# A change to a kernel

A Trainium2 kernel in Tile for eight cores. Each change is traced through the code before it is run; then its result is given, and at the end why.

## The inputs

From the reference program:

~~~python
D_MODEL = 1024
BATCH = 1
SEQ = 256
DEPTH = 2
CHUNK = 64
N_A_LAYERS = max(1, DEPTH // 2)
N_B_LAYERS = DEPTH - N_A_LAYERS
GLA_HEADS = 4
GLA_DK = D_MODEL // 2 // GLA_HEADS
GLA_DV = D_MODEL // GLA_HEADS
GLA_GATE_RANK = 16
GLA_GATE_TAU = 16.0
GLA_HK = GLA_HEADS * GLA_DK
GLA_HV = GLA_HEADS * GLA_DV
GLA_IN = 2 * GLA_HK + 2 * GLA_HV + GLA_GATE_RANK
DIFF_HEADS = 8
DIFF_DH = D_MODEL // (2 * DIFF_HEADS)
DIFF_DV = 2 * DIFF_DH
DIFF_QK = DIFF_HEADS * DIFF_DH
Q_BLOCK = 128
REL_BUCKETS = 32
REL_MAX_DIST = 128
MOE_GROUPS = 4
MOE_EXPERTS_PER_GROUP = 4
MOE_EXPERTS = MOE_GROUPS * MOE_EXPERTS_PER_GROUP
MOE_TOPK = 2
MOE_FF = D_MODEL // 2
DEEPNORM_ALPHA = (2.0 * DEPTH) ** 0.25
DEEPNORM_BETA = (8.0 * DEPTH) ** -0.25
LN_EPS = 1e-5
NEG_INF = -1e30
kernel_name = 'hybrid_gla_diffattn_hmoe_yoco'
_drawn_inputs = setup_float32
def setup_float32(seed: int = 0) -> dict:
    key = jax.random.key(0)
    ks = jax.random.split(key, 24)
    def nrm(k, shape, scale):
        return jax.random.normal(k, shape, jnp.float32) * scale
    D = D_MODEL
    return {
        'x': nrm(ks[0], (BATCH, SEQ, D), 1.0),
        'a_w_in': nrm(ks[1], (N_A_LAYERS, D, GLA_IN), D ** -0.5),
        'a_w_gate2': nrm(ks[2], (N_A_LAYERS, GLA_GATE_RANK, GLA_HK), GLA_GATE_RANK ** -0.5),
        'a_b_gate': nrm(ks[3], (N_A_LAYERS, GLA_HK), 0.1),
        'a_g_norm': 1.0 + nrm(ks[4], (N_A_LAYERS, GLA_HV), 0.02),
        'a_w_out': nrm(ks[5], (N_A_LAYERS, GLA_HV, D), GLA_HV ** -0.5 * DEEPNORM_BETA),
        'kv_w': nrm(ks[6], (D, 2 * DIFF_QK + DIFF_HEADS * DIFF_DV), D ** -0.5),
        'b_w_q': nrm(ks[7], (N_B_LAYERS, D, 2 * DIFF_QK), D ** -0.5),
        'b_lam_q1': nrm(ks[8], (N_B_LAYERS, DIFF_DH), 0.1),
        'b_lam_k1': nrm(ks[9], (N_B_LAYERS, DIFF_DH), 0.1),
        'b_lam_q2': nrm(ks[10], (N_B_LAYERS, DIFF_DH), 0.1),
        'b_lam_k2': nrm(ks[11], (N_B_LAYERS, DIFF_DH), 0.1),
        'b_g_sub': 1.0 + nrm(ks[12], (N_B_LAYERS, DIFF_DV), 0.02),
        'b_w_out': nrm(ks[13], (N_B_LAYERS, DIFF_HEADS * DIFF_DV, D), (DIFF_HEADS * DIFF_DV) ** -0.5 * DEEPNORM_BETA),
        'rel_table': nrm(ks[14], (REL_BUCKETS, DIFF_HEADS), 0.2),
        'moe_w_group': nrm(ks[15], (DEPTH, D, MOE_GROUPS), D ** -0.5),
        'moe_b_group': nrm(ks[16], (DEPTH, MOE_GROUPS), 0.01),
        'moe_w_router': nrm(ks[17], (DEPTH, D, MOE_EXPERTS), D ** -0.5),
        'moe_b_router': nrm(ks[18], (DEPTH, MOE_GROUPS, MOE_EXPERTS_PER_GROUP), 0.01),
        'moe_w_gate': nrm(ks[19], (DEPTH, MOE_EXPERTS, D, MOE_FF), D ** -0.5),
        'moe_w_up': nrm(ks[20], (DEPTH, MOE_EXPERTS, D, MOE_FF), D ** -0.5),
        'moe_w_down': nrm(ks[21], (DEPTH, MOE_EXPERTS, MOE_FF, D), MOE_FF ** -0.5 * DEEPNORM_BETA),
        'ln_g': 1.0 + nrm(ks[22], (DEPTH, 2, D), 0.02),
        'ln_b': nrm(ks[23], (DEPTH, 2, D), 0.02),
    }
def setup_float32(seed=0):
    import zlib
    import numpy as np
    out = dict(_drawn_inputs(seed))
    spreads = {}
    factors = {'a_b_gate': 4.601,
     'a_g_norm': 7.799,
     'b_lam_k1': 8.0,
     'b_lam_q2': 8.0,
     'b_g_sub': 8.0,
     'moe_b_group': 7.457,
     'moe_b_router': 7.872}
    for name, (base, spread) in spreads.items():
        noise = np.random.default_rng([zlib.crc32(name.encode()), seed]).standard_normal(out[name].shape)
        drawn = base * np.exp(spread * noise) if base else spread * noise
        out[name] = jnp.asarray(drawn.astype(out[name].dtype))
    for name, factor in factors.items():
        out[name] = (out[name] * factor).astype(out[name].dtype)
    return out
def setup_inputs():
    return {k: jnp.asarray(v).astype(jnp.bfloat16) for k, v in setup_float32(0).items()}
~~~

## The kernel

This version passes the check below. Parts that the changes do not touch are left out, as marked.

~~~python
import math
import numpy as np
import concourse.bass as bass
from concourse import mybir
BF = mybir.dt.bfloat16
F32 = mybir.dt.float32
I32 = mybir.dt.int32
ALU = mybir.AluOpType
ACT = mybir.ActivationFunctionType
AX = mybir.AxisListType
G = [list(range(8))]
R8 = ("core_a", "core_b", "hbm")
R4 = ("core_a", "core_b")
ALPHA = 4.0 ** 0.25
EPS = 1e-5
LAMBDA_INIT = 0.8 - 0.6 * math.exp(-0.3)
CAPS = (64, 96)
def input_shard_spec():
    return {
        "a_w_gate2": (None, None, R4),
        "a_b_gate": (None, R4),
        "a_g_norm": (None, R8),
        "a_w_out": (None, R8, None),
        "b_w_out": (None, R8, None),
        "rel_table": (None, R8),
        "moe_w_gate": (None, R8, None, None),
        "moe_w_up": (None, R8, None, None),
        "moe_w_down": (None, R8, None, None),
    }
def rel_bucket_of(rel):
    n = abs(rel)
    base = 16 if rel > 0 else 0
    if n < 8:
        return base + n
    large = 8
    for i, edge in enumerate(BUCKET_EDGES):
        if n >= edge:
            large = 9 + i
    return base + min(large, 15)
BUCKET_EDGES = (12, 16, 23, 32, 46, 64, 91)
C_ID, C_TRI, C_PRE, C_PM, C_U, C_CH, C_END = 0, 128, 256, 384, 512, 576, 578
B_E, B_SJ, B_END = 0, 384, 512
def token_key(p):
    return (p // 64) * 16 + p % 16
def pair_key(p):
    return (p // 32) * 16 + p % 16
def row_block():
    p = np.arange(128)
    rows = np.tile(np.concatenate([p, token_key(p), pair_key(p)])[None, :], (128, 1))
    cols = np.stack([p, p // 64 * 64, ((p // 16) % 4) * 32 + token_key(p), p % 16, p % 16 + 16, p // 64, token_key(p), pair_key(p)], 1)
    return np.concatenate([rows, cols], 1).astype(np.float32)
def short_block():
    c = np.zeros((32, B_END), np.float32)
    for idx in range(383):
        c[rel_bucket_of(idx - 255), B_E + idx] = 1.0
    p = np.arange(128)
    c[(p // 16) % 4, B_SJ + p] = 1.0
    return c
def kernel(tc, ins, outs):
# ... lines 60 to 69 left out
    with ExitStack() as es:
        sb = es.enter_context(tc.sbuf_pool(name="sb", bufs=1))
        wk_ = es.enter_context(tc.sbuf_pool(name="wk", bufs=2))
        ps = es.enter_context(tc.psum_pool(name="ps", bufs=7))
        pz = es.enter_context(tc.psum_pool(name="pz", bufs=1))
        dr = es.enter_context(tc.tile_pool(name="dr", bufs=1, space=bass.MemoryType.DRAM))
        def bank(dt=F32, cols=512):
            return ps.tile([128, cols], dt, name="bank", tag="bank")
        def T(name, shape, dt=BF):
            return sb.tile(shape, dt, name=name)
        def dma(after=None, **kw):
            d = tc.keep_in_program_order(nc.sync.dma_start(**kw))
            for g in after or ():
                tc.add_manual_dep(d.ins, g.ins.name, sync_dep)
            return d
# ... lines 85 to 92 left out
        def load_rw(l, put):
            for part, n in enumerate(("moe_w_group", "moe_w_router")):
                put(out=rwp[part][:, l], in_=ins[n][l].rearrange("(j c h) e -> c j (h e)", j=4, h=2))
        load_rw(0, nc.scalar.dma_start)
        sel = T("sel", [128, 128], F32)
        col = row[:, 0:128]
        def cmp(dst, src, k, op, mul=None):
            nc.vector.tensor_scalar(dst, src, sca[:, k:k + 1], mul, op0=op, **({} if mul is None else dict(op1=ALU.mult)))
        cmp(cst[:, C_ID:C_ID + 128], col, 0, ALU.is_equal)
# ... lines 102 to 147 left out
        def moe_pieces(l):
            out_ = []
            for e in range(2):
                for dst, n in ((ewg[l][e], "moe_w_gate"), (ewu[l][e], "moe_w_up")):
                    src = ins[n][l, e].rearrange("(k p) f -> p k f", p=128)
                    for h in range(2):
                        out_.append((dst[:, h * 4:(h + 1) * 4, :], src[:, h * 4:(h + 1) * 4, :]))
            for h in range(2):
                for e in range(2):
                    src = ins["moe_w_down"][l, e].rearrange("(k p) f -> p k f", p=128)
                    out_.append((ewd[l][e][:, :, h * 512:(h + 1) * 512], src[:, :, h * 512:(h + 1) * 512]))
            return out_
        pieces = [moe_pieces(l) for l in range(2)]
        def split(l, at, k):
            dst, src = pieces[l][at]
            pieces[l][at:at + 1] = [(dst[:, :k], src[:, :k]), (dst[:, k:], src[:, k:])]
        split(0, 6, 1)
        def load_pieces(l, n, after=None):
            for _ in range(n):
                dst, src = pieces[l].pop(0)
                dma(after, out=dst, in_=src)
        wqk = T("wqk", [128, 8, 4, 64])
        wav = T("wav", [128, 8, 128])
        kvw = ins["kv_w"][:, :].rearrange("(k p) f -> p k f", p=128)
        qw = ins["b_w_q"][0].rearrange("(k p) f -> p k f", p=128)
        def load_attn_qk(after=None):
            for i, (src, base) in enumerate(((qw, 0), (qw, 512), (kvw, 0), (kvw, 512))):
                dma(after, out=wqk[:, :, i, :], in_=src[:, :, bass.ds(pid_s * 64 + base, 64)])
        def load_attn_v(after=None):
            dma(after, out=wo[1][:], in_=ins["b_w_out"][0])
            dma(after, out=wav[:], in_=kvw[:, :, bass.ds(pid_s * 128 + 1024, 128)])
        load_pieces(0, 3)
        ones_bf = T("ones_bf", [128, 512])
        nc.vector.memset(ones_bf[:], 1.0)
        ones32 = T("ones32", [1, 128], F32)
# ... lines 183 to 187 left out
        copy_rr = [0]
        def evac(dst, src):
            copy_rr[0] ^= 1
            if copy_rr[0]:
                return nc.vector.tensor_copy(dst, src)
            return nc.scalar.copy(dst, src)
        mm = nc.tensor.matmul
        eps_t = T("eps_t", [128, 1], F32)
        nc.vector.memset(eps_t[:], EPS)
        scr = T("scr", [128, 1], F32)
        pinned = tc.keep_in_program_order
        order_dep = mybir.DependencyInfo(mybir.DependencyClass.NoSync, mybir.DependencyReason.DATA)
        def table(f, behind=None):
            a = nc.scalar.activation(scr[:], eps_t[:], f)
            gates["table"] = a
            if behind is None:
                pinned(a)
            else:
                tc.add_manual_dep(a.ins, behind.ins.name, order_dep)
        gates = {}
        def warm(n):
            b = bank()
            for _ in range(n):
                pinned(mm(b[:], lhsT=ones_bf[:, 0:128], rhs=ones_bf[:], start=True, stop=True))
# ... lines 212 to 259 left out
        td = dr.tile([128 * 384], BF, name="td")
        skew = td[127:127 + 128 * 383].rearrange("(p f) -> p f", p=128)
        nc.vector.tensor_tensor(kd[:], kp[:, 0:256], ek[:, 0:256], op=ALU.mult)
        S = T("S", [128, 3, 128], F32)
# ... lines 264 to 291 left out
        def ln_params(hf, put):
            for i, dst in enumerate((lng, lnb)):
                b = bank()
                pinned(mm(b[:], lhsT=sht[0:4, B_SJ:B_SJ + 128], rhs=lnp[:, i, hf * 2:hf * 2 + 2, :], start=True, stop=True))
                pinned(put(dst[:, hf * 2:hf * 2 + 2, :].rearrange("p a f -> p (a f)"), b[:]))
# ... lines 297 to 304 left out
        osq = T("osq", [128, 256])
        pinned(nc.scalar.activation(osq[:], op2[:, 0:256], ACT.Square))
        rstd = T("rstd", [128, 2], F32)
        rsd = T("rsd", [128, 2], F32)
        ybuf = T("ybuf", [128, 2, 1024])
        recv = T("recv", [128, 2, 1024])
        def outproj0():
            b = bank()
            for tt in range(2):
                pinned(mm(b[:, tt:tt + 1], lhsT=osq[:, tt * 128:(tt + 1) * 128], rhs=onesq[:, 0:1], start=True, stop=True))
            pinned(nc.scalar.copy(ssq[:], b[:, 0:2]))
            for t in range(2):
                for hf in range(2):
                    b = bank()
                    pinned(mm(b[:], lhsT=og[:, t * 128:(t + 1) * 128], rhs=wo[0][:, hf * 512:(hf + 1) * 512], start=True, stop=True))
                    dst = ybuf[:, t, hf * 512:(hf + 1) * 512]
                    if hf == 0:
                        v_ = pinned(nc.vector.tensor_copy(dst, b[:]))
                    else:
                        a_ = pinned(nc.scalar.copy(dst, b[:]))
            return v_, a_
# ... lines 326 to 328 left out
        alphaI = T("alphaI", [128, 128], F32)
# ... lines 330 to 336 left out
        def ln_columns():
            b = bank(BF, 1024)
            for l in range(2):
                for i in range(2):
                    for hf in range(2):
                        c = ((l * 2 + i) * 2 + hf) * 4
                        pinned(nc.tensor.transpose(b[:, c:c + 4], lnp[:, i, 2 * l, hf:256:2], ident[0:4, 0:4]))
                        half = slice(hf * 128, (hf + 1) * 128)
                        pinned(nc.tensor.transpose(b[:, 32 + c:36 + c], lnp[:, i, 2 * l, half], ident[0:4, 0:4]))
            pinned(nc.vector.tensor_copy(gbT[:].rearrange("p l i h j -> p (l i h j)"), b[:, 0:32]))
            pinned(nc.vector.tensor_copy(gbE[:].rearrange("p l i h j -> p (l i h j)"), b[:, 32:64]))
        def norm_evac(l, k, dst, src):
            g, b = (gbE[:, l, i, k % 2, k // 2:k // 2 + 1] for i in range(2))
            if k % 2 == 0:
                nc.vector.tensor_scalar(dst, src, g, b, op0=ALU.mult, op1=ALU.add)
            else:
                nc.scalar.activation(dst, src, ACT.Identity, scale=g, bias=b)
        def router_prep(l):
            for part, c0, w in ((0, 0, 4), (1, 4, 16)):
                pinned(nc.scalar.copy(rw[:, l, :, c0:c0 + w], rwp[part][:, l].rearrange("c j (h e) -> c (j h) e", h=2)))
            for hf in range(2):
                pinned(nc.vector.tensor_tensor(
                    rwg[:, l].rearrange("p (j h) e -> p h j e", h=2)[:, hf], rw[:, l].rearrange("p (j h) e -> p h j e", h=2)[:, hf],
                    gbT[:, l, 0, hf].unsqueeze(2).to_broadcast([128, 4, 20]), op=ALU.mult))
        def router_consts(l, b):
            pinned(mm(b[:, 20:40], lhsT=ones_bf[0:1, 0:128], rhs=rb[:, l, :], start=True, stop=False))
            for k in range(8):
                pinned(mm(b[:, 20:40], lhsT=gbT[:, l, 1, k % 2, k // 2:k // 2 + 1].to_broadcast([128, 128]), rhs=rw[:, l, k, :],
                          start=False, stop=(k == 7)))
            for k in range(8):
                pinned(mm(b[:, 0:20], lhsT=nones[:], rhs=rwg[:, l, k, :], start=(k == 0), stop=(k == 7)))
        def router_keep(l, b):
            pinned(nc.vector.tensor_copy(rc[:, l].rearrange("p a e -> p (a e)"), b[:, 0:40]))
        own = T("own", [128, 2, 64])
        nc.gpsimd.memset(own[:], 0.0)
        zero = T("zero", [128, 128])
        nc.gpsimd.memset(zero[:], 0.0)
        hi = float(np.float32(ALPHA).astype(ml_dtypes.bfloat16))
        mine = nc.vector.snap(pid_v * 16)
        for part, v in enumerate((hi, ALPHA - hi)):
            for u in range(2):
                nc.vector.tensor_scalar(own[:, part, u * 48:u * 48 + 16], ident[:, bass.ds(mine, 16)], v, None, op0=ALU.mult)
        def residual_x():
            b = pz.tile([128, 512], F32, name="zb")
            pinned(mm(b[:, 0:256], lhsT=zero[:], rhs=ones_bf[:, 0:256], start=True, stop=False))
            for part in range(2):
                for u in range(2):
                    for g in range(4):
                        c0 = (g % 2) * 512 + u * 256
                        pinned(mm(b[g * 32:(g + 1) * 32, 0:256], lhsT=own[:, part, u * 32:u * 32 + 32],
                                  rhs=x_sb[:, g // 2, c0:c0 + 256], start=False, stop=False, tile_position=(0, g * 32)))
            return b
        def residual(res):
            b = pz.tile([128, 512], F32, name="zb")
            pinned(mm(b[:, 0:256], lhsT=alphaI[:], rhs=res, start=True, stop=False))
            return b
        ROWS = ((0, 0), (0, 1), (1, 0), (1, 1))
        HALVES = ((0, 0), (1, 0), (0, 1), (1, 1))
        def to_owner(b, order, mode=0):
            with tc.collective(replica_groups=G, shared_outs=[recv[:], ssr[:]] if mode else [recv[:]], sems=2 if mode else 1) as cc:
                m = 0
                def small(src):
                    return cc.remote_dma_broadcast_einops(
                        ssr[:], src, remote_sem=cc.sems[1], rearrange="R (S i) t -> S (R i) t", sizes=dict(S=8, i=16))
                if mode == 1:
                    m = small(ssq[:])
                n = 0
                for k, (t, hf) in enumerate(order):
                    cols = slice(hf * 512, (hf + 1) * 512)
                    n += cc.remote_dma_broadcast_einops(
                        recv[:, t, cols], ybuf[:, t, cols], remote_sem=cc.sems[0],
                        rearrange="R (S i) f -> S (R i) f", sizes=dict(S=8, i=16))
                    if mode == 2 and k == 3:
                        m = small(rstd[:])
                if mode:
                    cc.wait_inc(cc.sems[1], m, acquire=[ssr[:]])
                r = ssr
                if mode == 1:
                    q = bank()
                    pinned(mm(q[:, 0:2], lhsT=pair[:], rhs=ssr[:], start=True, stop=True))
                    pinned(nc.scalar.activation(rsd[:], q[:, 0:2], ACT.Sqrt, bias=eps_t[:]))
                    pinned(nc.vector.reciprocal(rstd[:], rsd[:]))
                    r = rstd
                if mode:
                    for t in range(2):
                        pinned(nc.vector.tensor_scalar(cu0[:, t, :], cst[:, C_U:C_U + 64], r[:, t:t + 1], None, op0=ALU.mult))
                if mode == 1:
                    q = bank()
                    router_consts(0, q)
                    router_keep(0, q)
                    ln_params(0, nc.scalar.copy)
                cc.wait_inc(cc.sems[0], n, acquire=[recv[:]])
            for u in range(2):
                for g in range(4):
                    c0 = (g % 2) * 512 + u * 256
                    lhsT = cu0[:, g // 2, u * 32:u * 32 + 32] if mode else cst[:, C_U + u * 32:C_U + u * 32 + 32]
                    mm(b[g * 32:(g + 1) * 32, 0:256], lhsT=lhsT,
                       rhs=recv[:, g // 2, c0:c0 + 256], start=False, stop=(u == 1), tile_position=(0, g * 32))
            return b
        hb = T("hb", [128, 256])
        h32 = T("h32", [128, 256], F32)
        zf = T("zf", [128, 256], F32)
        zu = T("zu", [128, 256], F32)
        zs = T("zs", [128, 256], F32)
        st2 = T("st2", [128, 2], F32)
        lnt = T("lnt", [128, 4], F32)
        def owner_ln(i, b):
            z = b[:, 0:256]
            nc.scalar.activation(zs[:], z, ACT.Square, accum_out=st2[:, 1:2])
            nc.vector.tensor_scalar(zf[:], z, 1.0, 0.0, op0=ALU.mult, op1=ALU.add, accum_out=st2[:, 0:1])
            s = bank()
            mm(s[:, 0:2], lhsT=sel[:], rhs=st2[:], start=True, stop=True)
            if i == 1:
                warm(4)
            nvar, sd, rs = (lnt[:, k:k + 1] for k in range(3))
            mean = s[:, 0:1]
            nc.vector.tensor_scalar(nvar, mean, mean, s[:, 1:2], op0=ALU.mult, op1=ALU.subtract)
            sq = nc.scalar.activation(sd, nvar, ACT.Sqrt, bias=eps_t[:], scale=-1.0)
            gates["sq"] = sq
            if i < 3:
                table(ACT.Exp, sq)
                gates["exp"] = gates["table"]
            nc.vector.scalar_tensor_tensor(zu[:], zf[:], mean, lng[:, i, :], op0=ALU.subtract, op1=ALU.mult)
            nc.vector.reciprocal(rs, sd)
            gates["hb"] = nc.vector.scalar_tensor_tensor(hb[:], zu[:], rs, lnb[:, i, :], op0=ALU.mult, op1=ALU.add)
            if i < 3:
                nc.vector.scalar_tensor_tensor(h32[:], zu[:], rs, lnb[:, i, :], op0=ALU.mult, op1=ALU.add)
        hT = T("hT", [128, 2, 128])
        def transpose_h():
            b = bank(BF, 1024)
            for hf in range(2):
                nc.tensor.transpose(b[:, hf * 128:(hf + 1) * 128], hb[:, hf * 128:(hf + 1) * 128], cst[:, C_PM:C_PM + 128])
            gates["hT"] = pinned(nc.vector.tensor_copy(hT[:].rearrange("p h t -> p (h t)"), b[:, 0:256]))
        hall = T("hall", [128, 2, 1024])
        w2 = T("w2", [128, 2, 2], F32)
        cmb = T("cmb", [32, 16], F32)
        lnt2 = T("lnt2", [32, 4], F32)
        sel32 = T("sel32", [128, 32], F32)
        nc.gpsimd.tensor_copy(sel32[:].rearrange("p (t i) -> p t i", t=2), sel[:].rearrange("p (t j i) -> p t j i", t=2, j=4)[:, :, 0, :])
        zb = T("zb", [128, 256])
        router_out = [None, None]
        def norm_route(l, bz):
            i = 2 * l
            z = bz[:, 0:256]
            gates["zb"] = pinned(nc.vector.tensor_scalar(zb[:], z, 1.0, 0.0, op0=ALU.mult, op1=ALU.add, accum_out=st2[:, 0:1]))
            pinned(nc.scalar.activation(zs[:], z, ACT.Square, accum_out=st2[:, 1:2]))
            bt = bank(BF, 1024)
            for hf in range(2):
                pinned(nc.tensor.transpose(bt[:, hf * 128:(hf + 1) * 128], zb[:, hf:256:2], cst[:, C_PM:C_PM + 128]))
            pinned(nc.vector.tensor_copy(hT[:].rearrange("p h t -> p (h t)"), bt[:, 0:256]))
            s = bank()
            s2 = bank()
            pinned(mm(s2[0:32, 0:2], lhsT=sel32[:], rhs=st2[:], start=True, stop=True))
            pinned(mm(s[:, 0:2], lhsT=sel[:], rhs=st2[:], start=True, stop=True))
            b = bank()
            for j in range(4):
                for hf in range(2):
                    k = j * 2 + hf
                    pinned(mm(b[0:32, 0:20], lhsT=hT[:, hf, j * 32:(j + 1) * 32],
                              rhs=rwg[:, l, k, :], start=(k == 0), stop=(k == 7)))
            nvar, sd, rs = (lnt[:, k:k + 1] for k in range(3))
            mean = s[:, 0:1]
            nv2, sd2, rs2 = (lnt2[:, k:k + 1] for k in range(3))
            mean2 = s2[0:32, 0:1]
            pinned(nc.vector.tensor_scalar(nv2, mean2, mean2, s2[0:32, 1:2], op0=ALU.mult, op1=ALU.subtract))
            pinned(nc.vector.tensor_scalar(nvar, mean, mean, s[:, 1:2], op0=ALU.mult, op1=ALU.subtract))
            pinned(nc.scalar.activation(sd2, nv2, ACT.Sqrt, bias=eps_t[0:32], scale=-1.0))
            sq = pinned(nc.scalar.activation(sd, nvar, ACT.Sqrt, bias=eps_t[:], scale=-1.0))
            table(ACT.Exp, sq)
            u = wk_.tile([32, 20], F32, name="u")
            pinned(nc.vector.scalar_tensor_tensor(u[:], rc[0:32, l, 0], mean2, b[0:32, 0:20], op0=ALU.mult, op1=ALU.add))
            pinned(nc.vector.reciprocal(rs2, sd2))
            lg = wk_.tile([32, 20], F32, name="lg")
            pinned(nc.vector.scalar_tensor_tensor(lg[:], u[:], rs2, rc[0:32, l, 1], op0=ALU.mult, op1=ALU.add))
            pinned(nc.vector.reciprocal(rs, sd))
            gates["hb"] = pinned(nc.vector.tensor_scalar(hb[:], zb[:], mean, rs, op0=ALU.subtract, op1=ALU.mult))
            gm = wk_.tile([32, 8], F32, name="gm")
            ngm, gs, rg, nm, es_, rq = (gm[:, k:k + 1] for k in range(6))
            pinned(nc.vector.tensor_reduce(ngm, lg[:, 0:4], axis=AX.X, op=ALU.max, negate=True))
            with tc.collective(replica_groups=G, shared_outs=[hall[:], w2[:]], sems=2) as cc:
                n = 0
                for t in range(2):
                    n += cc.remote_dma_broadcast_einops(
                        hall[:, t, :], hb[t * 64:(t + 1) * 64, :], remote_sem=cc.sems[0],
                        repeat="R (j i) f -> S (R i) (j f)", sizes=dict(j=4, i=16, f=256))
                ge = wk_.tile([32, 4], F32, name="ge")
                pen = wk_.tile([32, 4], F32, name="pen")
                pinned(nc.vector.tensor_scalar(pen[:], lg[:, 0:4], ngm, 1e30, op0=ALU.add, op1=ALU.mult))
                em = wk_.tile([32, 16], F32, name="em")
                pinned(nc.vector.tensor_tensor(em[:].rearrange("p (g e) -> p g e", g=4), lg[:, 4:20].rearrange("p (g e) -> p g e", g=4),
                                               pen[:].unsqueeze(2).to_broadcast([32, 4, 4]), op=ALU.add))
                pinned(nc.vector.tensor_reduce(nm, em[:], axis=AX.X, op=ALU.max, negate=True))
                m8 = wk_.tile([32, 8], F32, name="m8")
                pinned(nc.vector.max(m8[:], em[:]))
                ex = wk_.tile([32, 16], F32, name="ex")
                router_out[1] = pinned(nc.scalar.activation(ex[:], em[:], ACT.Exp, bias=nm))
                pinned(nc.scalar.activation(ge[:], lg[:, 0:4], ACT.Exp, bias=ngm, accum_out=gs))
                ex2 = wk_.tile([32, 16], F32, name="ex2")
                gates["ex2"] = pinned(nc.vector.scalar_tensor_tensor(ex2[:], em[:], m8[:, 1:2], ex[:], op0=ALU.is_ge, op1=ALU.mult, accum_out=es_))
                pinned(nc.vector.reciprocal(rq, es_))
                pinned(nc.vector.reciprocal(rg, gs))
                gates["cmb"] = router_out[0] = pinned(nc.vector.tensor_scalar(cmb[:], ex2[:], rq, rg, op0=ALU.mult, op1=ALU.mult))
                if l == 0:
                    warm(9)
                else:
                    warm(9)
                m = cc.remote_dma_broadcast_einops(
                    w2[:], cmb[:], remote_sem=cc.sems[1],
                    rearrange="R (t i) (S e) -> S (R i) t e", sizes=dict(S=8, t=2, i=16, e=2))
                pinned(nc.vector.scalar_tensor_tensor(zu[:], z, mean, lng[:, i, :], op0=ALU.subtract, op1=ALU.mult))
                pinned(nc.vector.scalar_tensor_tensor(h32[:], zu[:], rs, lnb[:, i, :], op0=ALU.mult, op1=ALU.add))
                cc.wait_inc(cc.sems[0], n, acquire=[hall[:]])
                cc.wait_inc(cc.sems[1], m, acquire=[w2[:]])
        iota = row[:, 1:97]
        posm = T("posm", [128, 4], F32)
        w2h = T("w2h", [128, 4], F32)
        P_ = T("P_", [128, 2, 2 * 96])
        Pw = T("Pw", [128, 2, 2 * 96])
        PwT = T("PwT", [128, 2, 256])
        xe = xT
        hd = T("hd", [128, 2, 4, 128])
        tg = T("tg", [128, 2, 384], F32)
# ... lines 559 to 564 left out
        def moe_round(l):
            C = CAPS[l]
# ... lines 567 to 570 left out
            for t in range(2):
                pinned(nc.vector.tensor_tensor(Pv[:, t, :].rearrange("p (e s) -> p e s", e=2), it.unsqueeze(1).to_broadcast([128, 2, C]),
                                               posm[:, 2 * t:2 * t + 2].unsqueeze(2).to_broadcast([128, 2, C]), op=ALU.is_equal))
            nc.vector.tensor_scalar(w2h[:], w2[:].rearrange("p t e -> p (t e)"), 0.5, None, op0=ALU.mult)
            for t in range(2):
                nc.gpsimd.tensor_tensor(Pwv[:, t, :].rearrange("p (e s) -> p e s", e=2), Pv[:, t, :].rearrange("p (e s) -> p e s", e=2),
                                        w2h[:, 2 * t:2 * t + 2].unsqueeze(2).to_broadcast([128, 2, C]), op=ALU.mult)
            nc.vector.tensor_reduce(cnt_f[0:1, 0:1], cnt_src[-1][0:1, 4:6], axis=AX.X, op=ALU.max)
            nc.vector.tensor_copy(cnt_i[:], cnt_f[0:1, 0:1])
            kb = 512 // (2 * C)
            for q in range(8 // kb):
                b = bank()
                for kk in range(kb):
                    k = q * kb + kk
                    for t in range(2):
                        mm(b[:, kk * 2 * C:(kk + 1) * 2 * C], lhsT=hall[:, t, k * 128:(k + 1) * 128],
                           rhs=Pv[:, t, :], start=(t == 0), stop=(t == 1))
                for kk in range(kb):
                    norm_evac(l, q * kb + kk, xe[:, q * kb + kk, 0:2 * C], b[:, kk * 2 * C:(kk + 1) * 2 * C])
            for e in range(2):
                gb = []
                for w in (ewg[l][e], ewu[l][e]):
                    b = bank()
                    for m in range(4):
                        for k in range(8):
                            mm(b[:, m * C:(m + 1) * C], lhsT=w[:, k, m * 128:(m + 1) * 128], rhs=xe[:, k, e * C:(e + 1) * C],
                               start=(k == 0), stop=(k == 7))
                    gb.append(b[:, 0:4 * C])
                tgv, tuv = tg[:, e, 0:4 * C], tu[:, e, 0:4 * C]
                nc.scalar.activation(tgv, gb[0], ACT.Tanh, scale=0.5)
                nc.vector.scalar_tensor_tensor(tuv, tgv, 1.0, gb[0], op0=ALU.add, op1=ALU.mult)
                nc.vector.tensor_tensor(hd[:, e, :, 0:C], tuv.rearrange("p (m s) -> p m s", m=4),
# ... lines 603 to 632 left out
            for hf in range(2):
                for t in range(2):
                    b = bank()
                    cols = slice(hf * 512, (hf + 1) * 512)
                    if two:
                        mm(b[:], lhsT=PwT[:, 0, t * 128:(t + 1) * 128], rhs=ye[:, 0, cols], start=True, stop=True)
                    else:
                        for e in range(2):
                            mm(b[:], lhsT=PwT[0:C, e, t * 128:(t + 1) * 128], rhs=ye[0:C, e, cols], start=(e == 0), stop=(e == 1))
                    tail[t] = evac(ybuf[:, t, cols], b[:])
        def moe_dense(l):
            for t in range(2):
                b = bank(BF, 1024)
                for k in range(8):
                    nc.tensor.transpose(b[:, k * 128:(k + 1) * 128], hall[:, t, k * 128:(k + 1) * 128], ident)
                for k in range(8):
                    norm_evac(l, k, xe[:, k, t * 128:(t + 1) * 128], b[:, k * 128:(k + 1) * 128])
            tgd = tg[:].rearrange("p e s -> p (e s)")[:, 0:512]
            tud = tu[:].rearrange("p e s -> p (e s)")[:, 0:512]
            hdd = ye[:, 0, 0:512]
            for t in range(2):
                for e in range(2):
                    gb = []
                    for w in (ewg[l][e], ewu[l][e]):
                        b = bank()
                        for k in range(8):
                            mm(b[:], lhsT=xe[:, k, t * 128:(t + 1) * 128], rhs=w[:, k, :], start=(k == 0), stop=(k == 7))
                        gb.append(b)
                    nc.scalar.activation(tgd, gb[0][:], ACT.Tanh, scale=0.5)
                    nc.vector.scalar_tensor_tensor(tud, tgd, 1.0, gb[0][:], op0=ALU.add, op1=ALU.mult)
                    nc.vector.scalar_tensor_tensor(hdd, tud, w2h[:, 2 * t + e:2 * t + e + 1], gb[1][:], op0=ALU.mult, op1=ALU.mult)
                    b = bank(BF, 1024)
                    for m in range(4):
                        nc.tensor.transpose(b[:, m * 128:(m + 1) * 128], hdd[:, m * 128:(m + 1) * 128], ident)
                    evac(hd[:, e, :, :].rearrange("p m s -> p (m s)"), b[:, 0:512])
                for hf in range(2):
                    b = bank()
                    for e in range(2):
                        for m in range(4):
                            mm(b[:], lhsT=hd[:, e, m, :], rhs=ewd[l][e][:, m, hf * 512:(hf + 1) * 512],
                               start=(e + m == 0), stop=(e + m == 4))
                    evac(hall[:, t, hf * 512:(hf + 1) * 512], b[:])
            nc.gpsimd.tensor_copy(ybuf[:], hall[:])
        def moe(l, loads):
            C = CAPS[l]
            w2f = w2[:].rearrange("p t e -> p (t e)")
            mask = wk_.tile([128, 4], BF, name="mask")
# ... lines 680 to 689 left out
            moe_round(l)
            z = residual(h32[:])
            loads(tuple(tail.values()))
            n = nc.values_load(cnt_i[0:1, 0:1], engines=(mybir.EngineType.PE, mybir.EngineType.DVE, mybir.EngineType.Activation, mybir.EngineType.Pool),
                               min_val=0, max_val=256)
            with tc.If(n > C):
                moe_dense(l)
            nc.scalar.activation(scr[:], ybuf[:, 1, 1023:1024], ACT.Sqrt, bias=eps_t[:], scale=0.0)
            return z
        gs_ = outproj0()
        load_pieces(0, 3, gs_)
        z = residual_x()
        ln_columns()
        router_prep(0)
        to_owner(z, ROWS, 1)
        norm_route(0, z)
        load_pieces(0, 1, (gates["hb"],))
        load_pieces(0, 6, (gates["ex2"],))
        dma(out=td[:].rearrange("(p f) -> p f", p=128), in_=trow[:])
        load_attn_qk()
        for i, n in enumerate(("b_lam_q1", "b_lam_k1", "b_lam_q2", "b_lam_k2")):
            dma(out=lamv[:, i, :], in_=ins[n][:, :])
        dma(out=gsub[:], in_=ins["b_g_sub"][:, :].rearrange("o p -> p o"))
        dma(out=Bt[0:64, 0:192], in_=skew[0:64, 0:192])
        dma(out=Bt[64:128, :], in_=skew[64:128, 0:256])
        def loads0(g):
            load_pieces(1, 1, g)
            load_rw(1, dma)
            load_attn_v(g)
# ... lines 719 to 736 left out
        for t in range(2):
            K = 128 * (t + 1)
# ... lines 739 to 743 left out
        lb = pz.tile([128, 512], F32, name="zb")
# ... lines 745 to 748 left out
        with tc.collective(replica_groups=G, shared_outs=[hTa[:]], sems=1) as cc:
            n = cc.remote_dma_broadcast_einops(hTa[:], hT[:].rearrange("p h t -> p (h t)"), remote_sem=cc.sems[0], repeat="R p f -> S p R f")
            cc.wait_inc(cc.sems[0], n, acquire=[hTa[:]])
        hv = hTa[:].rearrange("p r (h j t i) -> p h j t r i", h=2, t=2, j=4)
        def hblk(k):
            return hv[:, k % 2, k // 2]
# ... lines 755 to 775 left out
        obs = [None, None]
        def heads(t):
            obs[t] = [bank(), bank()]
            for ob in obs[t]:
                for kk in range(t + 1):
                    pinned(mm(ob[:, 0:128], lhsT=va[:, kk, :], rhs=wT[:, t + kk, :], start=(kk == 0), stop=(kk == t)))
        for t in (1, 0):
            for sc in range(2):
                K = 128 * (t + 1)
# ... lines 785 to 788 left out
        for t in (1, 0):
            K = 128 * (t + 1)
            bs = sb_[2 * t:2 * t + 2]
            st = wk_.tile([128, 6], F32, name="st")
            pb = wk_.tile([128, 512], BF, name="pb")
# ... lines 794 to 798 left out
            dg = wk_.tile([128, 2, 128], BF, name="dg")
            nc.vector.tensor_scalar(dg[:, 0, :], ident, st[:, 4:5], None, op0=ALU.mult)
            last_dg = nc.vector.tensor_scalar(dg[:, 1, :], ident, st[:, 5:6], lam, op0=ALU.mult, op1=ALU.mult)
            if t == 1:
                va_copy = nc.vector.tensor_copy(va[:].rearrange("p t v -> p (t v)"), vb[:, 0:256])
                tc.add_manual_dep(va_copy.ins, last_dg.ins.name, order_dep)
# ... lines 805 to 809 left out
            if t == 1:
                nc.vector.tensor_copy(wT[:, 1:3, :].rearrange("p a b -> p (a b)"), b[:, 0:K])
            else:
                tb0 = b
            if t == 1:
                heads(1)
        table(ACT.Sqrt, last_exp)
        sb2 = bank()
        outs1 = {}
        def rows(t):
            cols = slice(t * 128, (t + 1) * 128)
            pinned(nc.vector.tensor_scalar(og[:, cols], obs[t][0][:, 0:128], gs2[:, 0:1], None, op0=ALU.mult))
            pinned(nc.scalar.activation(osq[:, cols], obs[t][1][:, 0:128], ACT.Square))
        def project(t, hf):
            b = outs1[t, hf] = bank()
            pinned(mm(b[:], lhsT=og[:, t * 128:(t + 1) * 128], rhs=wo[1][:, hf * 512:(hf + 1) * 512], start=True, stop=True))
        def keep(t, hf, put):
            return pinned(put(ybuf[:, t, hf * 512:(hf + 1) * 512], outs1[t, hf][:]))
        rows(1)
        pinned(nc.vector.tensor_copy(wT[:, 0, :], tb0[:, 0:128]))
        project(1, 0)
        heads(0)
        project(1, 1)
        g0 = keep(1, 0, nc.scalar.copy)
        rows(0)
        g1 = keep(1, 1, nc.scalar.copy)
        project(0, 0)
        project(0, 1)
        for t in (1, 0):
            pinned(mm(sb2[:, t:t + 1], lhsT=osq[:, t * 128:(t + 1) * 128], rhs=onesq2[:, 0:1], start=True, stop=True))
        keep(0, 0, nc.vector.tensor_copy)
        keep(0, 1, nc.scalar.copy)
        pinned(nc.scalar.activation(rsd[:], sb2[:, 0:2], ACT.Sqrt, bias=eps_t[:]))
        gs_ = (pinned(nc.vector.reciprocal(rstd[:], rsd[:])),)
        router_keep(1, lb)
        z = residual(h32[:])
        load_pieces(1, 2, gs_)
        to_owner(z, ((1, 0), (1, 1), (0, 0), (0, 1)), 2)
        norm_route(1, z)
        load_pieces(1, 3, (gates["ex2"],))
        z = moe(1, lambda g: None)
        to_owner(z, HALVES)
        owner_ln(3, z)
        ov = out[0].rearrange("(t p) d -> t p d", p=128)
        with tc.collective(replica_groups=G, shared_outs=[hall[:]], sems=2) as cc:
            ns = [cc.remote_dma_broadcast_einops(
                hall[:, t, :], hb[t * 64:(t + 1) * 64, :], remote_sem=cc.sems[t],
                repeat="R (j i) f -> S (R i) (j f)", sizes=dict(j=4, i=16, f=256)) for t in range(2)]
            for t in range(2):
                cc.wait_inc(cc.sems[t], ns[t], acquire=[hall[:, t, :]])
        for t in range(2):
            nc.sync.dma_start(out=ov[t], in_=hall[:, t, :])
~~~

## The check

Each version is built for the chip and then run in the instruction-level simulator with its race detector on. The run must end, and the outputs must be finite and agree with the reference within bounds. A version can fail by a data race, a semaphore race, a deadlock, NaN or inf, wrong values, a read of memory that it has not written, or a refusal by the build. The simulator fills memory that was never written with NaN and refuses most reads of bytes that still belong to an earlier tile. Tile gives a tile its slot at its first write; tiles of one tag take their slots in the order in which the code first writes them, while other ready work may be reordered; a deadlock over slots is found when the kernel is built. The race detector takes semaphore waits and drains, with what follows from them, as order. Queue order serves between TensorE's matmuls and transposes, except in the row-tile case below; on another engine it does not order a compute instruction's write after an earlier compute instruction's read, whatever the distance. It also counts as data races, when nothing orders them, two engines on one PSUM bank and 32-partition quadrant, reads included; two matmuls from different row tiles of one tiling mode into one bank and quadrant; and two Pool instructions in which different Q7 cores both read or both write the same 16 partitions, the cores being counted from each operand's start partition. A wait on an engine's compute instruction covers its earlier compute instructions. Most reads of SBUF or PSUM bytes last written under another tensor's name are refused, padding included.

## Change 1, to the kernel above

~~~diff
--- before.py
+++ after.py
@@ -161,7 +161,9 @@
         def split(l, at, k):
             dst, src = pieces[l][at]
             pieces[l][at:at + 1] = [(dst[:, :k], src[:, :k]), (dst[:, k:], src[:, k:])]
-        split(0, 6, 1)
+        split(0, 6, 3)
+        split(0, 6, 2)
+        split(0, 3, 1)
         def load_pieces(l, n, after=None):
             for _ in range(n):
                 dst, src = pieces[l].pop(0)
@@ -176,7 +178,7 @@
         def load_attn_v(after=None):
             dma(after, out=wo[1][:], in_=ins["b_w_out"][0])
             dma(after, out=wav[:], in_=kvw[:, :, bass.ds(pid_s * 128 + 1024, 128)])
-        load_pieces(0, 3)
+        load_pieces(0, 4)
         ones_bf = T("ones_bf", [128, 512])
         nc.vector.memset(ones_bf[:], 1.0)
         ones32 = T("ones32", [1, 128], F32)
@@ -345,9 +347,9 @@
                         pinned(nc.tensor.transpose(b[:, 32 + c:36 + c], lnp[:, i, 2 * l, half], ident[0:4, 0:4]))
             pinned(nc.vector.tensor_copy(gbT[:].rearrange("p l i h j -> p (l i h j)"), b[:, 0:32]))
             pinned(nc.vector.tensor_copy(gbE[:].rearrange("p l i h j -> p (l i h j)"), b[:, 32:64]))
-        def norm_evac(l, k, dst, src):
+        def norm_evac(l, k, dst, src, on_vector):
             g, b = (gbE[:, l, i, k % 2, k // 2:k // 2 + 1] for i in range(2))
-            if k % 2 == 0:
+            if on_vector:
                 nc.vector.tensor_scalar(dst, src, g, b, op0=ALU.mult, op1=ALU.add)
             else:
                 nc.scalar.activation(dst, src, ACT.Identity, scale=g, bias=b)
@@ -377,7 +379,8 @@
             for u in range(2):
                 nc.vector.tensor_scalar(own[:, part, u * 48:u * 48 + 16], ident[:, bass.ds(mine, 16)], v, None, op0=ALU.mult)
         def residual_x():
-            b = pz.tile([128, 512], F32, name="zb")
+            return residual_x1(pz.tile([128, 512], F32, name="zb")), residual_x1(bank())
+        def residual_x1(b):
             pinned(mm(b[:, 0:256], lhsT=zero[:], rhs=ones_bf[:, 0:256], start=True, stop=False))
             for part in range(2):
                 for u in range(2):
@@ -387,12 +390,13 @@
                                   rhs=x_sb[:, g // 2, c0:c0 + 256], start=False, stop=False, tile_position=(0, g * 32)))
             return b
         def residual(res):
-            b = pz.tile([128, 512], F32, name="zb")
-            pinned(mm(b[:, 0:256], lhsT=alphaI[:], rhs=res, start=True, stop=False))
-            return b
+            bs = pz.tile([128, 512], F32, name="zb"), bank()
+            for b in bs:
+                pinned(mm(b[:, 0:256], lhsT=alphaI[:], rhs=res, start=True, stop=False))
+            return bs
         ROWS = ((0, 0), (0, 1), (1, 0), (1, 1))
         HALVES = ((0, 0), (1, 0), (0, 1), (1, 1))
-        def to_owner(b, order, mode=0):
+        def to_owner(bs, order, mode=0):
             with tc.collective(replica_groups=G, shared_outs=[recv[:], ssr[:]] if mode else [recv[:]], sems=2 if mode else 1) as cc:
                 m = 0
                 def small(src):
@@ -406,7 +410,7 @@
                     n += cc.remote_dma_broadcast_einops(
                         recv[:, t, cols], ybuf[:, t, cols], remote_sem=cc.sems[0],
                         rearrange="R (S i) f -> S (R i) f", sizes=dict(S=8, i=16))
-                    if mode == 2 and k == 3:
+                    if mode == 2 and k == 2:
                         m = small(rstd[:])
                 if mode:
                     cc.wait_inc(cc.sems[1], m, acquire=[ssr[:]])
@@ -426,13 +430,11 @@
                     router_keep(0, q)
                     ln_params(0, nc.scalar.copy)
                 cc.wait_inc(cc.sems[0], n, acquire=[recv[:]])
-            for u in range(2):
-                for g in range(4):
+            for b, u, g in ((b, u, g) for b in bs for u in range(2) for g in range(4)):
                     c0 = (g % 2) * 512 + u * 256
                     lhsT = cu0[:, g // 2, u * 32:u * 32 + 32] if mode else cst[:, C_U + u * 32:C_U + u * 32 + 32]
                     mm(b[g * 32:(g + 1) * 32, 0:256], lhsT=lhsT,
                        rhs=recv[:, g // 2, c0:c0 + 256], start=False, stop=(u == 1), tile_position=(0, g * 32))
-            return b
         hb = T("hb", [128, 256])
         h32 = T("h32", [128, 256], F32)
         zf = T("zf", [128, 256], F32)
@@ -441,8 +443,8 @@
         st2 = T("st2", [128, 2], F32)
         lnt = T("lnt", [128, 4], F32)
         def owner_ln(i, b):
-            z = b[:, 0:256]
-            nc.scalar.activation(zs[:], z, ACT.Square, accum_out=st2[:, 1:2])
+            z, z2 = (x[:, 0:256] for x in b)
+            nc.scalar.activation(zs[:], z2, ACT.Square, accum_out=st2[:, 1:2])
             nc.vector.tensor_scalar(zf[:], z, 1.0, 0.0, op0=ALU.mult, op1=ALU.add, accum_out=st2[:, 0:1])
             s = bank()
             mm(s[:, 0:2], lhsT=sel[:], rhs=st2[:], start=True, stop=True)
@@ -471,15 +473,17 @@
         w2 = T("w2", [128, 2, 2], F32)
         cmb = T("cmb", [32, 16], F32)
         lnt2 = T("lnt2", [32, 4], F32)
+        mhalf = T("mhalf", [128, 1], F32)
+        nc.gpsimd.memset(mhalf[:], -0.5)
         sel32 = T("sel32", [128, 32], F32)
         nc.gpsimd.tensor_copy(sel32[:].rearrange("p (t i) -> p t i", t=2), sel[:].rearrange("p (t j i) -> p t j i", t=2, j=4)[:, :, 0, :])
         zb = T("zb", [128, 256])
         router_out = [None, None]
         def norm_route(l, bz):
             i = 2 * l
-            z = bz[:, 0:256]
+            z, z2 = (x[:, 0:256] for x in bz)
             gates["zb"] = pinned(nc.vector.tensor_scalar(zb[:], z, 1.0, 0.0, op0=ALU.mult, op1=ALU.add, accum_out=st2[:, 0:1]))
-            pinned(nc.scalar.activation(zs[:], z, ACT.Square, accum_out=st2[:, 1:2]))
+            pinned(nc.scalar.activation(zs[:], z2, ACT.Square, accum_out=st2[:, 1:2]))
             bt = bank(BF, 1024)
             for hf in range(2):
                 pinned(nc.tensor.transpose(bt[:, hf * 128:(hf + 1) * 128], zb[:, hf:256:2], cst[:, C_PM:C_PM + 128]))
@@ -487,44 +491,44 @@
             s = bank()
             s2 = bank()
             pinned(mm(s2[0:32, 0:2], lhsT=sel32[:], rhs=st2[:], start=True, stop=True))
-            pinned(mm(s[:, 0:2], lhsT=sel[:], rhs=st2[:], start=True, stop=True))
             b = bank()
             for j in range(4):
                 for hf in range(2):
                     k = j * 2 + hf
                     pinned(mm(b[0:32, 0:20], lhsT=hT[:, hf, j * 32:(j + 1) * 32],
                               rhs=rwg[:, l, k, :], start=(k == 0), stop=(k == 7)))
+            pinned(mm(s[:, 0:2], lhsT=sel[:], rhs=st2[:], start=True, stop=True))
             nvar, sd, rs = (lnt[:, k:k + 1] for k in range(3))
             mean = s[:, 0:1]
             nv2, sd2, rs2 = (lnt2[:, k:k + 1] for k in range(3))
             mean2 = s2[0:32, 0:1]
             pinned(nc.vector.tensor_scalar(nv2, mean2, mean2, s2[0:32, 1:2], op0=ALU.mult, op1=ALU.subtract))
-            pinned(nc.vector.tensor_scalar(nvar, mean, mean, s[:, 1:2], op0=ALU.mult, op1=ALU.subtract))
-            pinned(nc.scalar.activation(sd2, nv2, ACT.Sqrt, bias=eps_t[0:32], scale=-1.0))
-            sq = pinned(nc.scalar.activation(sd, nvar, ACT.Sqrt, bias=eps_t[:], scale=-1.0))
+            sq = pinned(nc.scalar.activation(sd2, nv2, ACT.Sqrt, bias=eps_t[0:32], scale=-1.0))
             table(ACT.Exp, sq)
             u = wk_.tile([32, 20], F32, name="u")
             pinned(nc.vector.scalar_tensor_tensor(u[:], rc[0:32, l, 0], mean2, b[0:32, 0:20], op0=ALU.mult, op1=ALU.add))
             pinned(nc.vector.reciprocal(rs2, sd2))
             lg = wk_.tile([32, 20], F32, name="lg")
             pinned(nc.vector.scalar_tensor_tensor(lg[:], u[:], rs2, rc[0:32, l, 1], op0=ALU.mult, op1=ALU.add))
-            pinned(nc.vector.reciprocal(rs, sd))
-            gates["hb"] = pinned(nc.vector.tensor_scalar(hb[:], zb[:], mean, rs, op0=ALU.subtract, op1=ALU.mult))
+            pinned(nc.vector.tensor_scalar(nvar, mean, mean, s[:, 1:2], op0=ALU.mult, op1=ALU.subtract))
+            pinned(nc.vector.tensor_scalar(sd, nvar, -1.0, EPS, op0=ALU.mult, op1=ALU.add))
+            pinned(nc.gpsimd.tensor_tensor(rs, sd, mhalf[:], op=ALU.pow))
             gm = wk_.tile([32, 8], F32, name="gm")
             ngm, gs, rg, nm, es_, rq = (gm[:, k:k + 1] for k in range(6))
             pinned(nc.vector.tensor_reduce(ngm, lg[:, 0:4], axis=AX.X, op=ALU.max, negate=True))
+            ge = wk_.tile([32, 4], F32, name="ge")
+            pen = wk_.tile([32, 4], F32, name="pen")
+            pinned(nc.vector.tensor_scalar(pen[:], lg[:, 0:4], ngm, 1e30, op0=ALU.add, op1=ALU.mult))
+            em = wk_.tile([32, 16], F32, name="em")
+            pinned(nc.vector.tensor_tensor(em[:].rearrange("p (g e) -> p g e", g=4), lg[:, 4:20].rearrange("p (g e) -> p g e", g=4),
+                                           pen[:].unsqueeze(2).to_broadcast([32, 4, 4]), op=ALU.add))
+            gates["hb"] = pinned(nc.vector.tensor_scalar(hb[:], zb[:], mean, rs, op0=ALU.subtract, op1=ALU.mult))
             with tc.collective(replica_groups=G, shared_outs=[hall[:], w2[:]], sems=2) as cc:
                 n = 0
                 for t in range(2):
                     n += cc.remote_dma_broadcast_einops(
                         hall[:, t, :], hb[t * 64:(t + 1) * 64, :], remote_sem=cc.sems[0],
                         repeat="R (j i) f -> S (R i) (j f)", sizes=dict(j=4, i=16, f=256))
-                ge = wk_.tile([32, 4], F32, name="ge")
-                pen = wk_.tile([32, 4], F32, name="pen")
-                pinned(nc.vector.tensor_scalar(pen[:], lg[:, 0:4], ngm, 1e30, op0=ALU.add, op1=ALU.mult))
-                em = wk_.tile([32, 16], F32, name="em")
-                pinned(nc.vector.tensor_tensor(em[:].rearrange("p (g e) -> p g e", g=4), lg[:, 4:20].rearrange("p (g e) -> p g e", g=4),
-                                               pen[:].unsqueeze(2).to_broadcast([32, 4, 4]), op=ALU.add))
                 pinned(nc.vector.tensor_reduce(nm, em[:], axis=AX.X, op=ALU.max, negate=True))
                 m8 = wk_.tile([32, 8], F32, name="m8")
                 pinned(nc.vector.max(m8[:], em[:]))
@@ -548,7 +552,7 @@
                 cc.wait_inc(cc.sems[0], n, acquire=[hall[:]])
                 cc.wait_inc(cc.sems[1], m, acquire=[w2[:]])
         iota = row[:, 1:97]
-        posm = T("posm", [128, 4], F32)
+        posm = T("posm", [128, 4])
         w2h = T("w2h", [128, 4], F32)
         P_ = T("P_", [128, 2, 2 * 96])
         Pw = T("Pw", [128, 2, 2 * 96])
@@ -577,7 +581,7 @@
                                         w2h[:, 2 * t:2 * t + 2].unsqueeze(2).to_broadcast([128, 2, C]), op=ALU.mult)
             nc.vector.tensor_reduce(cnt_f[0:1, 0:1], cnt_src[-1][0:1, 4:6], axis=AX.X, op=ALU.max)
             nc.vector.tensor_copy(cnt_i[:], cnt_f[0:1, 0:1])
-            kb = 512 // (2 * C)
+            kb = 2
             for q in range(8 // kb):
                 b = bank()
                 for kk in range(kb):
@@ -586,7 +590,7 @@
                         mm(b[:, kk * 2 * C:(kk + 1) * 2 * C], lhsT=hall[:, t, k * 128:(k + 1) * 128],
                            rhs=Pv[:, t, :], start=(t == 0), stop=(t == 1))
                 for kk in range(kb):
-                    norm_evac(l, q * kb + kk, xe[:, q * kb + kk, 0:2 * C], b[:, kk * 2 * C:(kk + 1) * 2 * C])
+                    norm_evac(l, q * kb + kk, xe[:, q * kb + kk, 0:2 * C], b[:, kk * 2 * C:(kk + 1) * 2 * C], q % 2 == 0)
             for e in range(2):
                 gb = []
                 for w in (ewg[l][e], ewu[l][e]):
@@ -646,7 +650,7 @@
                 for k in range(8):
                     nc.tensor.transpose(b[:, k * 128:(k + 1) * 128], hall[:, t, k * 128:(k + 1) * 128], ident)
                 for k in range(8):
-                    norm_evac(l, k, xe[:, k, t * 128:(t + 1) * 128], b[:, k * 128:(k + 1) * 128])
+                    norm_evac(l, k, xe[:, k, t * 128:(t + 1) * 128], b[:, k * 128:(k + 1) * 128], t == 0)
             tgd = tg[:].rearrange("p e s -> p (e s)")[:, 0:512]
             tud = tu[:].rearrange("p e s -> p (e s)")[:, 0:512]
             hdd = ye[:, 0, 0:512]
@@ -697,7 +701,7 @@
             nc.scalar.activation(scr[:], ybuf[:, 1, 1023:1024], ACT.Sqrt, bias=eps_t[:], scale=0.0)
             return z
         gs_ = outproj0()
-        load_pieces(0, 3, gs_)
+        load_pieces(0, 4, gs_)
         z = residual_x()
         ln_columns()
         router_prep(0)
@@ -816,10 +820,15 @@
         table(ACT.Sqrt, last_exp)
         sb2 = bank()
         outs1 = {}
+        osc = T("osc", [128, 128])
         def rows(t):
             cols = slice(t * 128, (t + 1) * 128)
             pinned(nc.vector.tensor_scalar(og[:, cols], obs[t][0][:, 0:128], gs2[:, 0:1], None, op0=ALU.mult))
-            pinned(nc.scalar.activation(osq[:, cols], obs[t][1][:, 0:128], ACT.Square))
+            if t == 1:
+                pinned(nc.scalar.activation(osq[:, cols], obs[t][1][:, 0:128], ACT.Square))
+            else:
+                pinned(nc.vector.tensor_copy(osc[:], obs[t][1][:, 0:128]))
+                pinned(nc.vector.tensor_tensor(osq[:, cols], osc[:], osc[:], op=ALU.mult))
         def project(t, hf):
             b = outs1[t, hf] = bank()
             pinned(mm(b[:], lhsT=og[:, t * 128:(t + 1) * 128], rhs=wo[1][:, hf * 512:(hf + 1) * 512], start=True, stop=True))
@@ -834,12 +843,12 @@
         rows(0)
         g1 = keep(1, 1, nc.scalar.copy)
         project(0, 0)
-        project(0, 1)
         for t in (1, 0):
             pinned(mm(sb2[:, t:t + 1], lhsT=osq[:, t * 128:(t + 1) * 128], rhs=onesq2[:, 0:1], start=True, stop=True))
+        project(0, 1)
         keep(0, 0, nc.vector.tensor_copy)
+        pinned(nc.scalar.activation(rsd[:], sb2[:, 0:2], ACT.Sqrt, bias=eps_t[:]))
         keep(0, 1, nc.scalar.copy)
-        pinned(nc.scalar.activation(rsd[:], sb2[:, 0:2], ACT.Sqrt, bias=eps_t[:]))
         gs_ = (pinned(nc.vector.reciprocal(rstd[:], rsd[:])),)
         router_keep(1, lb)
         z = residual(h32[:])
@@ -851,11 +860,12 @@
         to_owner(z, HALVES)
         owner_ln(3, z)
         ov = out[0].rearrange("(t p) d -> t p d", p=128)
-        with tc.collective(replica_groups=G, shared_outs=[hall[:]], sems=2) as cc:
+        parts = [(t, slice(c * 512, (c + 1) * 512), slice(t * 64 + c * 32, t * 64 + c * 32 + 32)) for t in range(2) for c in range(2)]
+        with tc.collective(replica_groups=G, shared_outs=[hall[:]], sems=4) as cc:
             ns = [cc.remote_dma_broadcast_einops(
-                hall[:, t, :], hb[t * 64:(t + 1) * 64, :], remote_sem=cc.sems[t],
-                repeat="R (j i) f -> S (R i) (j f)", sizes=dict(j=4, i=16, f=256)) for t in range(2)]
-            for t in range(2):
-                cc.wait_inc(cc.sems[t], ns[t], acquire=[hall[:, t, :]])
-        for t in range(2):
-            nc.sync.dma_start(out=ov[t], in_=hall[:, t, :])
+                hall[:, t, cols], hb[rows, :], remote_sem=cc.sems[k],
+                repeat="R (j i) f -> S (R i) (j f)", sizes=dict(j=2, i=16, f=256)) for k, (t, cols, rows) in enumerate(parts)]
+            for k, (t, cols, rows) in enumerate(parts):
+                cc.wait_inc(cc.sems[k], ns[k], acquire=[hall[:, t, cols]])
+        for k, (t, cols, rows) in enumerate(parts):
+            (nc.sync if k % 2 == 0 else nc.scalar).dma_start(out=ov[t][:, cols], in_=hall[:, t, cols])
~~~

### Trace

1. Hunks in order.
 - `split` calls on `pieces[0]`; the first load goes from 3 to 4.
 - `norm_evac` takes its engine from a new argument.
 - `residual_x` and `residual` fill two PSUM tiles, a `zb` and a `bank`.
 - `to_owner` loops over both tiles. The `small(rstd[:])` send moves from k == 3 to k == 2.
 - `owner_ln` and `norm_route` square from `z2`.
 - `mhalf` [128,1] is new.
 - In `norm_route`, the `sel` matmul comes later, `rs` comes from a Pool `pow`, and `pen`/`em`/`hb` are reordered.
 - `posm` becomes bf16.
 - `kb` is fixed at 2; the `norm_evac` callers pass q or t parity.
 - The second load becomes 4.
 - `rows(0)` squares on VectorE through the new `osc`; the `sb2` matmuls and the `rsd` Sqrt move earlier.
 - The last collective has 4 semaphores and four output DMAs on two queues.

2. Do the pieces still add up? `moe_pieces` gives 8 gate/up pieces and 4 down pieces, 12 in all. `split(0, 6, 3)` cuts the four k-blocks of piece 6 into 3+1. `split(0, 6, 2)` cuts the 3 into 2+1. `split(0, 3, 1)` cuts piece 3 into 1+3. That is 15. The printed loads are 4, 4, 1 and 6, also 15. No block is dropped and no `pop(0)` meets an empty list.

3. Is each of the two residual tiles complete? In `residual_x1` the `zero` matmul with start=True covers all 128 partitions and columns 0:256, so its bits are set in all four quadrants. The `own` matmuls follow with start=False. `residual` does the same with `alphaI`. In `to_owner` the generator runs b outermost: (b0,u0,g0..3), (b0,u1,g0..3), then b1 likewise. Each tile gets eight adds, with `stop=(u == 1)` in the last four. All tile positions have row 0 and only columns differ, so no pair from different row tiles shares a bank. The Trainium skill's PSUM page says a matmul without `first_mm` adds where the bit is set. `z` and `z2` therefore hold equal sums.

4. Reads of those tiles: ScalarE squares `z2`, VectorE copies `z`. These are two tiles and so two banks. The accumulators go to `st2[:, 0:1]` and `st2[:, 1:2]`, disjoint words. The later `zu` reads `z` on VectorE only. No new pair of engines shares a bank.

5. Could the extra `bank` starve the seven slots? In layer 0, `z2` is first written after the `outproj0` banks. While it lives there pass the `ln_columns` bank, the two `q` tiles and the two `ln_params` banks, each with its own readers. `Square` frees it before `bt`, `s2`, `b` and `s` need more than they have. In `moe`, `z2` is written after `moe_round` and lives across `moe_dense`. That body holds at most three banks at a time (`gb` two, then a transpose or output bank), leaving spare slots out of six. No wait cycle arises there. The omitted part of `moe_round` writes its banks before `z2`.

6. Slots in the attention tail: first writes run obs[1] (2), `tb0`, outs1[1,0], obs[0] (2), outs1[1,1], outs1[0,0], `sb2`, outs1[0,1]. From outs1[0,0] on, slots come from obs[1] and `tb0`, which `rows(1)` and the `wT` copy read. Neither waits on a later matmul. ScalarE runs Square, keep(1,0), keep(1,1), Sqrt, keep(0,1). The Sqrt needs `sb2`, which needs `osq` from VectorE's `rows(0)`, which needs heads(0), already ahead on the PE queue. keep(0,1) frees only its own tile. The residual bank comes after `router_keep`. The order is acyclic.

7. `osc` is written by `tensor_copy(osc[:], obs[t][1][:, 0:128])`, shape [128,128], before `tensor_tensor(osq[:, cols], osc[:], osc[:])`. Both inputs start at partition 0, so no quadrant hazard arises. The added bf16 rounding is about 2^-9 per element, averaged over 128 squares. The DVE page warns that a same-engine read after a write needs a semaphore; both are Tile instructions on a tracked tile, and Tile emits it.

8. `k == 2` in mode 2 sends `rstd` after the third piece. `rstd` is written by the reciprocal above `to_owner`. `cc.sems[1]` still receives only m and `cc.sems[0]` only the four piece counts. No increment can stand in for another.

9. Normalisation arithmetic: `nvar = mean*mean - E2 = -var`; `sd = -nvar + EPS`; `rs = sd ** -0.5`. The base is var + 1e-5 and positive for these inputs. `mhalf` is memset to -0.5 on all 128 partitions earlier on Pool, and `sd` and `rs` are SBUF columns of `lnt`, so Pool touches no PSUM. Is `pow` legal on Pool? The Trainium skill does not say; nothing printed forbids it, and it remains an uncertainty. `hb` waits for `rs` through the `lnt` dependence, and the `pow` depends on VectorE work and the `mhalf` memset before it.

10. Moved router lines: `ngm` is reduced before `pen`, `pen` before `em`, and both still precede the `nm` reduction. `s` is written after `b` yet before the first read of `mean`, in `nvar`. The Exp table load hangs on the one remaining Sqrt, so no Sqrt follows it in this function.

11. `posm` as bf16: its write is in the left-out lines of `moe`. Token positions reach at most 256, and bf16 holds integers exactly to 256. The comparison targets are `row[:, 1:97]`, so 1 to 96. No slot can match wrongly on that account, and the is_equal operands are tensors, so no shared scalar dtype rule enters.

12. `kb = 2`: C=64 uses 256 columns and C=96 uses 384, both within 512. q runs 0..3 and k = 2q+kk covers 0..7. Each group closes before the next start=True in the bank, so cleared bits harm nothing. One engine now empties each bank. `g` and `b` still index by k. In `moe_dense` the t parity gives one engine per transpose bank.

13. Output: c=0 takes hb rows t*64..+32 to columns 0:512, which are j=0,1; c=1 takes the next 32 rows to 512:1024, j=2,3. This matches the old j=4 mapping. Each slice has its own semaphore, wait and acquire, and the four DMAs read those slices and write disjoint parts of `out`. The name `rows` is rebound only after the last call of the function.

14. Weighing: no traced suspicion became a fault. The riskiest new access is the `z2` read by ScalarE, closed by its own bank and by the generator `for b in bs for u in range(2) for g in range(4)`, which completes both sums. Residual doubt lies in Pool `pow` and the unseen `posm` writers. The forecast is a pass.

Verdict before the run: it passes the check (chance of passing: 84 in 100).

### Result

The version deadlocked.

~~~text
concourse.bass_interp.DeadlockException: Deadlock detected!
Tile bank_884 (needed by I-883, BassTileConditionalBlock from kernel.py::699) is waiting for a slot of tag 'bank' (without tag= or offset=, a tile's tag is its name) of pool 'ps' (bufs=7); only 1 of that tag's slots is held (by bank_862), but this control-flow block can't start until as many are free as its body uses.
If the tiles on a line above must be live at the same time, raise bufs= for their tag or give some of them another tag.
Core 0, ins I-1067, InstActivation from kernel.py::701 deadlocked waiting for instruction I-1066, InstTensorCopy from kernel.py::679 to complete in instruction I-1067
Core 0, ins I-1070, InstRemoteDMABroadcastHostgenTriggerAnt from kernel.py::410 deadlocked waiting for instruction I-1066, InstTensorCopy from kernel.py::679 to complete in instruction I-1070
Core 0, ins I-1071, InstRemoteDMABroadcastHostgenTriggerAnt from kernel.py::410 deadlocked waiting for instruction I-1066, InstTensorCopy from kernel.py::679 to complete in instruction I-1071
Core 0, ins I-1071, InstRemoteDMABroadcastHostgenTriggerAnt from kernel.py::410 deadlocked waiting for instruction I-1070, InstRemoteDMABroadcastHostgenTriggerAnt from kernel.py::410 to start in instruction I-1071
Core 0, ins I-1072, InstRemoteDMABroadcastHostgenTriggerAnt from kernel.py::410 deadlocked waiting for instruction I-1071, InstRemoteDMABroadcastHostgenTriggerAnt from kernel.py::410 to start in instruction I-1072
Core 0, ins I-1074, InstRemoteWaitInc from kernel.py::432 deadlocked wait
~~~

## Trying a fix

The message says that the conditional block at line 699, `with tc.If(n > C):`, cannot start: bank_862 holds one of the seven `bank` slots, and the block waits until as many are free as its body uses. `moe_dense` takes 2 + 12 + 4 = 18 `bank` tiles, enough to turn over all seven. The changed `residual` takes a second tile from `bank()`; `moe` writes it before the `If`, and its Square reads it only after `to_owner`, which sends the `ybuf` that the block writes. So bank_862, in all likelihood that tile, cannot be freed first. I-1067, I-1070 and I-1071 wait behind the block's last copy; the message is cut. With `moe_dense` left as it is, a repair must leave `bank` empty across the `If`. Moving a slot from `ps` to `pz` would squeeze the attention tail, so the second tile is filled after the block.

~~~diff
--- before.py
+++ after.py
@@ -390,9 +390,9 @@
                                   rhs=x_sb[:, g // 2, c0:c0 + 256], start=False, stop=False, tile_position=(0, g * 32)))
             return b
+        def residual1(b, res):
+            pinned(mm(b[:, 0:256], lhsT=alphaI[:], rhs=res, start=True, stop=False))
+            return b
         def residual(res):
-            bs = pz.tile([128, 512], F32, name="zb"), bank()
-            for b in bs:
-                pinned(mm(b[:, 0:256], lhsT=alphaI[:], rhs=res, start=True, stop=False))
-            return bs
+            return residual1(pz.tile([128, 512], F32, name="zb"), res), residual1(bank(), res)
         ROWS = ((0, 0), (0, 1), (1, 0), (1, 1))
         HALVES = ((0, 0), (1, 0), (0, 1), (1, 1))
@@ -693,5 +693,5 @@
             warm(2)
             moe_round(l)
-            z = residual(h32[:])
+            z = residual1(pz.tile([128, 512], F32, name="zb"), h32[:])
             loads(tuple(tail.values()))
             n = nc.values_load(cnt_i[0:1, 0:1], engines=(mybir.EngineType.PE, mybir.EngineType.DVE, mybir.EngineType.Activation, mybir.EngineType.Pool),
@@ -699,4 +699,5 @@
             with tc.If(n > C):
                 moe_dense(l)
+            z = z, residual1(bank(), h32[:])
             nc.scalar.activation(scr[:], ybuf[:, 1, 1023:1024], ACT.Sqrt, bias=eps_t[:], scale=0.0)
             return z
~~~

In both calls of `moe` only the `zb` tile, from its own pool, now lives across the `If`; the second tile is first written after it. `h32` is untouched by `moe_dense`, so both sums still start equal, and `moe` still returns a pair. The `residual` before `to_owner` in mode 2 has no `If` inside its lifetime. What remains is a fault the deadlock hid: the Pool `pow`, bf16 `posm` with its left-out writers, or the reordered attention tail. A pass is likelier. Chance of passing: 82 in 100.

The patched version passed the check.

The run confirms the cause and the patch: with the second tile's first write moved behind the block, the build completes and the check passes. It was not run on a chip. The patch cures the fault and keeps both tiles. It gives up only the early place of the second `alphaI` matmul in `moe`, which now comes after the block. The message does not name the source line of bank_862, so that it was the second tile was read from the code; the patch moves the first write of that tile alone, and its pass bears this out. The layer 0 call of `moe` and what follows it stand in left-out lines; only the layer 1 call can be followed in the printed code.

## Why change 1 failed

The rule that decides the case comes from the message: a control-flow block starts only when as many slots of a tag are free as its body uses. The message prints no figure. With one slot held and six free not sufficing, the need is likely all seven. Before the change only `zb` crossed the `If`, and it lives in `pz`, whose slot `moe_dense` does not use.

On a chip. The build stops while the instructions are being ordered, so no program exists and nothing reaches a chip.

The trace in hindsight. Step 5 went wrong. It did reach `moe_dense` with `z2` alive, but closed with "That body holds at most three banks at a time" and "leaving spare slots out of six". It assumed, unchecked, that the block takes slots one by one as its instructions run. The block is scheduled as a discrete unit, and its whole demand has to be free before it starts, so peak liveness inside the body was the wrong measure. The exact start rule is printed only in the message, though the unit rule already made one-by-one allocation doubtful.

The same step's forecast that no wait cycle arises there is refuted by the run. Step 14 carried the error on: it left the residual doubt with `pow` and the `posm` writers and forecast a pass. The patched version leaves the piece loads, `pow`, bf16 `posm` and the output split as they were, and it passed, so no second fault showed there.

To carry over. When a change keeps a pool tile alive across a Tile If, compare that tag's free slots at the block's start with the demand of the whole body, not with how many tiles the body has live at once.
